# A change to a kernel

A Trainium2 kernel in raw Bass. Each change is traced through the code before it is run; then its result is given, and at the end why.

## The inputs

From the reference program:

~~~python
D_MODEL = 2048
BATCH = 1
SEQ = 256
DEPTH = 1
GLA_HEADS = 4
GLA_DK = 256
GLA_DV = 512
GLA_GATE_RANK = 16
GLA_GATE_TEMP = 16.0
GLA_CHUNK = 64
DSA_HEADS = 16
DSA_HEAD_DIM = 128
IDX_HEADS = 16
IDX_DIM = 64
DSA_TOPK = 256
DSA_QBLOCK = 128
MEM_LEN = 256
XATTN_HEADS = 4
XATTN_HEAD_DIM = D_MODEL // XATTN_HEADS
PEER_HEADS = 8
PEER_NKEYS = 128
PEER_NEXPERTS = PEER_NKEYS * PEER_NKEYS
PEER_KEY_DIM = 256
PEER_HALF = PEER_KEY_DIM // 2
PEER_TOPK = 16
PEER_BLOCK = 64
ROPE_THETA = 10000.0
RMS_EPS = 1e-6
IN_WIDTHS = (
    GLA_HEADS * GLA_DK,
    GLA_HEADS * GLA_DK,
    GLA_HEADS * GLA_DV,
    GLA_HEADS * GLA_DV,
    GLA_GATE_RANK,
    DSA_HEADS * DSA_HEAD_DIM,
    DSA_HEAD_DIM,
    DSA_HEAD_DIM,
    IDX_HEADS * IDX_DIM,
    IDX_DIM,
    IDX_HEADS,
    D_MODEL,
    D_MODEL,
)
IN_DIM = sum(IN_WIDTHS)
kernel_name = "hybrid_gla_dsa_peer_block"
_drawn_inputs = setup_inputs
def setup_inputs(seed: int = 0) -> dict:
    key = jax.random.key(seed)
    ks = jax.random.split(key, 24)
    f32 = jnp.float32
    D = D_MODEL
    L = DEPTH
    def nrm(k, shape, scale):
        return jax.random.normal(k, shape, f32) * scale
    def gain(k, shape):
        return 1.0 + 0.02 * jax.random.normal(k, shape, f32)
    return {
        "x": nrm(ks[0], (BATCH, SEQ, D), 1.0),
        "mem": nrm(ks[1], (BATCH, MEM_LEN, D), 1.0),
        "positions": jnp.broadcast_to(jnp.arange(SEQ, dtype=jnp.int32), (BATCH, SEQ)),
        "norm_mix_g": gain(ks[2], (L, D)),
        "w_in": nrm(ks[3], (L, D, IN_DIM), D ** -0.5),
        "gla_gate_w2": nrm(ks[4], (L, GLA_GATE_RANK, GLA_HEADS * GLA_DK), GLA_GATE_RANK ** -0.5),
        "gla_gate_b": nrm(ks[5], (L, GLA_HEADS * GLA_DK), 0.1),
        "gla_head_norm_g": gain(ks[6], (L, GLA_HEADS, GLA_DV)),
        "w_proj_gla": nrm(ks[7], (L, GLA_HEADS * GLA_DV, D), (GLA_HEADS * GLA_DV) ** -0.5),
        "w_proj_dsa": nrm(ks[8], (L, DSA_HEADS * DSA_HEAD_DIM, D), (DSA_HEADS * DSA_HEAD_DIM) ** -0.5),
        "w_out": nrm(ks[9], (L, D, D), D ** -0.5),
        "norm_x_g": gain(ks[10], (L, D)),
        "norm_mem_g": gain(ks[11], (L, D)),
        "w_xq": nrm(ks[12], (L, D, XATTN_HEADS * XATTN_HEAD_DIM), D ** -0.5),
        "w_xk": nrm(ks[13], (L, D, XATTN_HEADS * XATTN_HEAD_DIM), D ** -0.5),
        "w_xv": nrm(ks[14], (L, D, XATTN_HEADS * XATTN_HEAD_DIM), D ** -0.5),
        "w_xo": nrm(ks[15], (L, XATTN_HEADS * XATTN_HEAD_DIM, D), (XATTN_HEADS * XATTN_HEAD_DIM) ** -0.5),
        "norm_ffn_g": gain(ks[16], (L, D)),
        "peer_wq": nrm(ks[17], (L, D, PEER_HEADS * PEER_KEY_DIM), D ** -0.5),
        "peer_sub_keys": nrm(ks[18], (L, PEER_HEADS, 2, PEER_NKEYS, PEER_HALF), PEER_HALF ** -0.5),
        "peer_u": nrm(ks[19], (L, PEER_NEXPERTS, D), D ** -0.5),
        "peer_v": nrm(ks[20], (L, PEER_NEXPERTS, D), 0.5),
        "norm_final_g": gain(ks[21], (D,)),
    }
def setup_inputs(seed=0):
    import zlib
    import numpy as np
    out = dict(_drawn_inputs(seed))
    spreads = {}
    factors = {'gla_head_norm_g': 2.787,
     'norm_x_g': 4.819,
     'norm_mem_g': 3.886,
     'norm_final_g': 7.622,
     'norm_ffn_g': 5.867}
    for name, (base, spread) in spreads.items():
        noise = np.random.default_rng([zlib.crc32(name.encode()), seed]).standard_normal(out[name].shape)
        drawn = base * np.exp(spread * noise) if base else spread * noise
        out[name] = jnp.asarray(drawn.astype(out[name].dtype))
    for name, factor in factors.items():
        out[name] = (out[name] * factor).astype(out[name].dtype)
    return out
~~~

## The kernel

This version passes the check below. Parts that the changes do not touch are left out, as marked.

~~~python
from contextlib import ExitStack, contextmanager
import numpy as np
import concourse.bass as bass
from concourse import mybir
F32 = mybir.dt.float32
F32R = mybir.dt.float32r
BF16 = mybir.dt.bfloat16
I32 = mybir.dt.int32
U32 = mybir.dt.uint32
ALU = mybir.AluOpType
ACT = mybir.ActivationFunctionType
AX = mybir.AxisListType
P = 128
T = 256
TT = T // P
D = 2048
KT = D // P
CH = 256
UQ = 4
UK = KT // UQ
# ... lines 21 to 23 left out
DSA_H, DH, IDX_H, IDX_D = 16, 128, 16, 64
TOPK = min(256, T // 4)
# ... lines 26 to 32 stand in the diff
EARLY = LATE[0]
# ... lines 34 to 49 stand in the diff
COLS_BY_VECTOR = 3
COLS = 6
ROWS_HELD = 2
MADE_AHEAD = 8
UNITS_A_GROUP = 7
# ... lines 55 to 69 left out
XV = WO + 4
XQ = XV + 4
XO = XQ + 4
PQ = XO + 4
END = PQ + 4
LEVELS = (64, 32, 16, 8, 4, 2, 1)
C_IDENT = 0
C_MASK = P
# ... lines 78 to 106 left out
        self.eng, self.sem, self.apart, self.base, self.n = eng, sem, apart, 0, 0
# ... lines 108 to 111 left out
        for ins in steps:
# ... lines 113 to 137 left out
def hybrid_block(nc, a):
    ctx = ExitStack()
    sems = {}
    def sem(name):
        if name not in sems:
            sems[name] = ctx.enter_context(nc.semaphore(name))
        return sems[name]
    base = (nc.sbuf_base + 63) // 64 * 64
    K = 1024
    def sb(name, shape, at, dt=F32):
        return nc.alloc_sbuf_tensor_at("b_" + name, [P] + list(shape), dt, offset=base + int(at))[:]
    RAW, HI, LO, ACTV, ATTN, HT, SCR, MRG, WRK, SML = (0, 32 * K, 48 * K, 64 * K, 96 * K, 128 * K, 144 * K, 160 * K,
# ... lines 150 to 201 left out
    hN = sb("hN", [TT, D], WRK)
    xnN = sb("xnN", [TT, D], HT)
    skN = sb("skN", [2 * PEER_H, P], MRG)
    skT = sb("skT", [2 * PEER_H, P], MRG + 8 * K)
    qp = sb("qp", [2, 2, T], MRG)
    sims = sb("sims", [GROUPS, 2, NKEYS], SCR)
    R = MRG + 4 * K
    sc2 = sb("sc2", [2, NKEYS], R + K)
# ... lines 210 to 229 stand in the diff
    consts = sb("consts", [C_END], SML)
    s1 = SML + 4 * ((C_END + 7) // 8 * 8)
# ... lines 232 to 242 left out
    turned = sb("turned", [3, T], SML + 4 * C_MASK)
    chosen = sb("chosen", [2, PTOP, PTOP], R + 2 * K)
    idx_all = sb("idx_all", [GROUPS * PTOP], s1 + 9 * K, U32)
# ... lines 246 to 258 left out
    gsum = sb("gsum", [8], s2 + 96)
    stat = sb("stat", [8], s2 + 128)
    gelu = sb("gelu", [PTOP], s2 + 288)
    isel_late = sb("isel_late", [2, PTOP], s2 + 480)
    dots = sb("dots", [EARLY * PTOP], s1 + 10 * K + 64)
# ... lines 264 to 268 left out
    ident = consts[:, C_IDENT:C_IDENT + P]
# ... lines 270 to 273 left out
    bank = [nc.alloc_psum_tensor(f"bank{n}", [P, 512], F32)[:] for n in range(8)]
# ... lines 275 to 279 left out
    units_used = sem("units_used")
    bank_free = [sem(f"bank_free{c}") for c in range(2)]
    def unit(p, c, q=0):
        return 8 * p + 4 * c + q
# ... lines 284 to 300 left out
    def multiply(pe, p, c, hi, lo, tokens_out=False, operand=None, behind=None):
# ... lines 302 to 323 left out
    def multiply_twin(pe, p, c, both, tokens_out=False, before=None, behind={}):
        wait(pe, bank_free[c], p)
        for q in range(UQ):
# ... lines 327 to 331 left out
            for wide in (True, False):
                if not wide and not tokens_out:
                    pe.wait_ge(w_split, unit(p, c, q) + 1)
                for n in range(2):
                    cols = slice(n * P, (n + 1) * P)
                    for k in range(UK):
                        kt = UK * q + k
                        first, last = q == 0 and k == 0, q == UQ - 1 and k == UK - 1
# ... lines 340 to 354 left out
    def evacuating(eng, split, p, evac, last=False):
# ... lines 356 to 381 left out
    def norm_scale(dve, link, tag, src, row, quarters=range(4)):
# ... lines 383 to 396 left out
    def operand_high(act, tag, src, hi):
        for q in range(4):
            if tag in NORMED:
                normed(act, tag, q + 1)
            act.activation(hi[:, 4 * q:4 * q + 4], src[:, 4 * q:4 * q + 4], ACT.Copy).then_inc(sem("operand_high"), 1)
# ... lines 402 to 404 left out
    def operand_low(eng, tag, src, hi, lo, pool=False, quarters=range(4)):
# ... lines 406 to 427 left out
    TURNED = ("x", "mem")
    def turn_in(pe, tag, src, steps=range(8)):
        before = nth(TURNED, tag, 8)
        for j in steps:
            wait(pe, sem("copied_in"), before + j - 3 if j > 3 else 0)
# ... lines 433 to 437 left out
    def copy_in(act, tag, dst, steps=range(8)):
        before = nth(TURNED, tag, 8)
        for j in steps:
# ... lines 441 to 453 stand in the diff
        if o < COLS_KEPT:
            return oct_kept[:, o]
        if o < COLS_KEPT + COLS_ASIDE:
            return oct_aside[:, o - COLS_KEPT]
        o -= COLS_KEPT + COLS_ASIDE
        return oct_ring[:, o] if o < COLS_RINGED else oct_kept[:, o - COLS_RINGED]
    def make_oct_cols(eng, o, done):
        for m in range(UNIT):
            at = P + UNIT * o + m
            ins = eng.tensor_scalar(oct_cols(o)[:, m], consts[:, C_IOTA:], turned[:, 1, at:at + 1], None, ALU.is_equal)
        ins.then_inc(sem(done), 1)
    def places(count, first, grow):
        place, back = [], []
        size = first
        for n in range(count):
            size += n in grow
# ... lines 470 to 477 stand in the diff
        return v_raw[tile_place[n // 2]][:, n % 2 * VCOLS:(n % 2 + 1) * VCOLS]
    def routes_in(g):
        extra = GROUPS - EARLY - 2
# ... lines 481 to 496 stand in the diff
        else:
            with eng.Fori(lo, hi) as i:
                body(i)
    FIRST_DQ, LAST_DQ = 2 * DQ, 2 * GB - 1
# ... lines 501 to 508 stand in the diff
    block = ctx.enter_context(nc.Block())
    @block.sync
    def _(sp):
        apart = Apart(sp, w_split)
        for half in range(2):
            d = slice(half * D // 2, (half + 1) * D // 2)
            sp.dma_start(xN[:, :, d], a["x"][0, :, d].rearrange("(t p) d -> p t d", p=P)).then_inc(sem(f"x_landed{half}"), 16)
        for dst, name, w in ((0, "i_k", IDX_D), (IDX_D, "i_k", IDX_D), (P, "d_k", DH), (2 * P, "d_v", DH), (3 * P, "i_w", IDX_H),
                             (3 * P + IDX_H, "g_low", RANK)):
# ... lines 518 to 521 left out
        def stream(first, lo, hi, w, col=0):
# ... lines 523 to 530 left out
        with sp.Fori(0, GLA_H) as h:
            load_pair(sp, apart, h * 3 + GL, [(w_in, h * DK + COL[n]) for n in ("g_q", "g_k")])
            load_pair(sp, apart, h * 3 + GL + 1, [(w_in, h * DV + COL["g_v"] + c * CH) for c in range(2)])
            load_pair(sp, apart, h * 3 + GL + 2, [(w_in, h * DV + COL["g_r"] + c * CH) for c in range(2)])
# ... lines 535 to 549 stand in the diff
        sp.wait_ge(sem("v_split"), 2 * NKEYS)
        sp.dma_start(gfin, a["norm_final_g"].partition_broadcast(P)).then_inc(sem("final_gain_landed"), 16)
        for t in range(TT):
            for n in range(4):
                sp.wait_ge(sem("out_ready"), 4 * t + n + 1)
                sp.dma_start(a["out"][0, t * P:(t + 1) * P, n * 512:(n + 1) * 512], hN[:, t, n * 512:(n + 1) * 512]
                             ).then_inc(sem("out_stored"), 16)
        sp.wait_ge(sem("out_stored"), 16 * TT * 4)
    @block.gpsimd
    def _(pool):
        apart = Apart(pool, sem("keep_ready"))
        def drop_hidden(out, in_, fill, done):
            pool.affine_select(out=out[:, 0:P], in_=in_[:, 0:P], compare_op=ALU.is_ge, fill=fill, base=0,
                               pattern=[[-1, P]], channel_multiplier=1)
            pool.affine_select(out=out[:, P:3 * P], in_=in_[:, P:3 * P], compare_op=ALU.is_ge, fill=fill, base=P,
                               pattern=[[-1, T]], channel_multiplier=1).then_inc(done, 1)
# ... lines 566 to 579 left out
        for t in range(TT):
            pool.dma_start(xnN[:, t], a["norm_ffn_g"][0].partition_broadcast(P)).then_inc(sem("ffn_gain_landed"), 16)
        u_rows = a["peer_u"][0]
        def gather_rows(g):
            pool.wait_ge(sem("routed"), g + 1)
            for k in range(PTOP):
# ... lines 586 to 628 stand in the diff
        for dst, src in ((gain_rows[G_MIX:G_X], a["norm_mix_g"][0].rearrange("(k p) -> k p", p=P)),
                         (gain_rows[G_X:G_MEM], a["norm_x_g"][0].rearrange("(k p) -> k p", p=P)),
# ... lines 631 to 635 left out
            act.dma_start(dst, src).then_inc(sem("gains_landed"), 16)
# ... lines 637 to 642 left out
        act.activation(stat[:, 0:2], gsum[:, 0:2], ACT.Sqrt, scale=1.0 / D, bias=const(EPSC)).then_inc(sem("x_root"), 1)
        copy_in(act, "x", hT, range(5, 8))
        act.wait_ge(sem("gains_turned"), 1)
        act.activation(gains, bank[7][:, 0:G_ROWS], ACT.Copy).then_inc(sem("gains_ready"), 1)
# ... lines 647 to 651 left out
        def swap_halves(src, w, done):
# ... lines 653 to 655 left out
            ins.then_inc(done, 1)
# ... lines 657 to 664 left out
        act.activation(low_rows, rows[:, :, DH + IDX_H:], ACT.Copy).then_inc(sem("small_copied"), 1)
# ... lines 666 to 718 left out
        def gate_step(first, gate_evac=sigmoid_gate):
# ... lines 720 to 730 left out
        act.activation(ge, ge, ACT.Exp, scale=-1.0).then_inc(sem("gate_exp"), 1)
# ... lines 732 to 838 left out
        for h in range(XH):
            def evac(p, c, h=h):
                multiplied(act, p, c)
                wait(act, sem("cross_scored"), h - 1)
                act.activation(qx[:, h % 2, 2 * c:2 * c + 2], proj[c], ACT.Copy).then_inc(bank_free[c], 1)
# ... lines 844 to 855 left out
        def turned_rows(i):
            for t in range(TT):
                act.wait_ge(sem("rows_turned"), 2 * i + t + 1)
                b = bank[2 + t]
                act.activation(scr[:, 2 * t:2 * t + 2].rearrange("p k t -> p (k t)"), b, ACT.Square,
                               accum_out=gsum[:, 4 * t + i:4 * t + i + 1])
                act.activation(hN[:, t, i * 512:(i + 1) * 512], b, ACT.Copy).then_inc(sem("h_rows"), 1)
# ... lines 863 to 875 left out
        def sims_out(j):
            act.wait_ge(sem("peer_scored"), j + 1)
            i, c = divmod(j, 2)
# ... lines 879 to 887 stand in the diff
            wait(act, sem("peer_scored"), j - 1)
            act.activation(qp[:, c], proj[c], ACT.Copy).then_inc(bank_free[c], 1)
        def peer_high(j, quarters):
            split_high(act, PQ + j // 2, j % 2, quarters)
        def gate_exp(g):
            act.wait_ge(sem("routed"), g + 1)
            act.activation(stat[:, 4:5], cv[:, 0:1], ACT.Copy, scale=-1.0).then_inc(sem("best_negated"), 1)
            act.wait_ge(sem("best_negated"), g + 1)
            act.activation(gates_all[:, g * PTOP:(g + 1) * PTOP], cv, ACT.Exp, bias=stat[:, 4:5],
# ... lines 897 to 904 stand in the diff
                at = UNIT * u + k
# ... lines 906 to 916 stand in the diff
                wait(act, sem("unit_spread"), u - ROWS_HELD + 1)
            apart_hot(distance(row, 0, u), distance(col_at(u), 1, u))
            act.activation(col_at(u), col_at(u), ACT.Relu, scale=-1.0, bias=1.0).then_inc(sem("cols_by_act"), 1)
            apart_hot(act.activation(row_ahead[:, u] if u < MADE_AHEAD else row, row, ACT.Relu, scale=-1.0, bias=1.0))
        def make_unit(u):
            row = row_hot[:, u % ROWS_HELD]
            if u >= MADE_AHEAD:
                mark_unit(u)
            else:
                wait(act, sem("unit_spread"), u - ROWS_HELD + 1)
            src = row_ahead[:, u] if u < MADE_AHEAD else row
            for k in range(UNIT):
                at = UNIT * u + k
# ... lines 930 to 933 left out
        def turn_over(n, tables):
            act.wait_ge(sem("tables_in_bank"), n + 1)
            lo, hi = tables
            act.activation(turned[:, lo:hi, 0:P], bank[0][:, 0:(hi - lo) * P].rearrange("p (n t) -> p n t", n=hi - lo), ACT.Copy
                           ).then_inc(sem("tables_turned"), 1)
            act.wait_ge(sem("tables_turned"), n + 1)
# ... lines 940 to 950 stand in the diff
            act.wait_ge(sem("dotted"), hi)
            return act.activation(w_all[:, lo:hi], dots[:, lo:hi], ACT.Gelu_apprx_tanh)
        def value_high(n):
            act.wait_ge(*landed(v_landed, tile_place, n // 2))
            if n >= 2:
                act.wait_ge(sem("v_high_used"), n - 1)
                act.wait_ge(sem("v_split"), n - 1)
            act.activation(v_hi[:, n % 2], raw_half(n), ACT.Copy).then_inc(sem("v_high"), 1)
# ... lines 959 to 966 stand in the diff
        act.wait_ge(sem("row_summed"), 1)
        act.activation(stat[:, 0:2], stat[:, 0:2], ACT.Sqrt, scale=1.0 / D, bias=const(EPSC)).then_inc(sem("row_root"), 1)
# ... lines 969 to 978 left out
            peer_out(j)
# ... lines 980 to 992 stand in the diff
                for u in range(3, MADE_AHEAD):
                    mark_unit(u)
        expert_gelu(0, PEER_H * PTOP).then_inc(sem("gelu_ready"), 1)
        turn_over(1, (2, 3))
# ... lines 997 to 1009 stand in the diff
        expert_gelu(EARLY * PTOP - 4, EARLY * PTOP).then_inc(sem("gelu_ready"), 1)
        turn_over_octets(3, (2, 3))
        for o in range(OCTETS):
            copy_octet(o)
        act.wait_ge(sem("spread_copied"), UNITS)
        weights_high(0)
        for n in range(STEPS):
            value_high(n)
            if n % PER_BATCH == 2 and n // PER_BATCH + 1 < NKEYS // BATCH:
                weights_high(n // PER_BATCH + 1)
            for m in late_at(n - 2):
# ... lines 1021 to 1029 stand in the diff
    @block.tensor
    def _(pe):
        pe.wait_ge(sem("consts_landed"), 16)
        for half in range(2):
            pe.wait_ge(sem(f"x_landed{half}"), 16)
            turn_in(pe, "x", xN, range(4 * half, 4 * half + 4))
        pe.wait_ge(sem("gains_landed"), 16 * 7)
        pe.transpose(bank[7][:, 0:G_ROWS], gain_rows[0:G_ROWS], ident[0:G_ROWS, 0:G_ROWS]).then_inc(sem("gains_turned"), 1)
# ... lines 1038 to 1133 left out
        def gla_head(h):
# ... lines 1135 to 1160 left out
            for e in range(4):
                b, o = bank[6 + e // 2], (e % 2) * T
                pe.matmul(b[:, o:o + T], vg[:, 0, e * P:(e + 1) * P], attn[:, 0:2], start=True, stop=False,
                          skip_group_check=True)
                mm = pe.matmul(b[:, o + P:o + T], vg[:, 1, e * P:(e + 1) * P], attn[:, 2], start=False, stop=True,
                               skip_group_check=True)
# ... lines 1167 to 1189 left out
        def run(first, lo, hi, both, tokens_out=False):
# ... lines 1191 to 1288 left out
        def turn_tables(n, tables, t, copied):
            wait(pe, sem("spread_copied"), copied)
# ... lines 1291 to 1294 left out
        def spread_unit(u):
            if u >= 2:
                pe.wait_ge(sem("spread_copied"), u - 1)
            pe.wait_ge(sem("cols_by_act"), u + 1)
            pe.wait_ge(sem("rows_by_act"), u + 1)
            for k in range(UNIT):
                mm = pe.matmul(bank[u % 2][:, k:UNIT * P:UNIT], col_at(u)[:, k], row_hot[:, u % ROWS_HELD, k], start=True,
                               stop=True)
# ... lines 1303 to 1324 stand in the diff
            for n in range(4 * BATCH):
                if n % PER_BATCH == 0:
# ... lines 1327 to 1341 stand in the diff
        pe.wait_ge(sem("routed"), PEER_H)
        turn_tables(0, (isel_all[:, 0], isel_all[:, 1]), 0, 0)
# ... lines 1344 to 1347 left out
        for u in range(HALF):
            spread_unit(u)
        pe.wait_ge(sem("weights_ready"), 2)
# ... lines 1351 to 1365 stand in the diff
        link = Chain(dve, sem("vector_step"), Apart(dve, sem("ones_ready")))
        dve.memset(ones, 1.0).then_inc(sem("ones_ready"), 1)
        for half in range(2):
            dve.wait_ge(sem(f"x_landed{half}"), 16)
# ... lines 1370 to 1401 left out
        def rope(src, n, cos_t, sin_t, out, done, bank_done=None):
# ... lines 1403 to 1407 left out
            dve.tensor_tensor(out, rot[:, 0:n], swap[:, 0:n], ALU.add).then_inc(done, 1)
# ... lines 1409 to 1511 left out
        link(dve.scalar_tensor_tensor(out=gz.rearrange(flat), in0=gz.rearrange(flat), scalar=0.0, in1=ge.rearrange(flat),
                                      op0=ALU.min, op1=ALU.subtract))
# ... lines 1514 to 1521 left out
        def gla_head(h):
# ... lines 1523 to 1540 left out
            def levels_added(lo, hi):
                for lev in range(lo, hi):
# ... lines 1543 to 1548 left out
                    src = b[:, 0:T].rearrange("p (b i) -> p b i", b=2)
# ... lines 1550 to 1623 left out
        def values_out(p, c):
            at = (2 * (p - XV) + c) * CH
# ... lines 1626 to 1672 left out
            evacuating(dve, split_low, XO + i, lambda p, c, i=i: residual_added(p, c, i))
            residual_low(dve, i)
# ... lines 1675 to 1682 stand in the diff
                 *[dve.match_replace(rest, v[:, 0:8], src, TAKEN) for v, i, src, rest in rows])
            step(*[dve.max(v[:, 8:16], rest) for v, i, src, rest in rows])
            step(*[dve.max_index(i[:, 8:16], v[:, 8:16], rest) for v, i, src, rest in rows])
# ... lines 1686 to 1688 left out
        def route(g, between=lambda: None):
# ... lines 1690 to 1693 left out
            at = slice(g * PTOP, (g + 1) * PTOP)
# ... lines 1695 to 1707 left out
            dve.scalar_tensor_tensor(out=idx_all[:, at], in0=isel[:, 0], scalar=float(NKEYS), in1=isel[:, 1],
                                     op0=ALU.mult, op1=ALU.add).then_inc(sem("routed"), 1)
        def normalize(lo, hi):
            dve.wait_ge(sem("gate_exped"), hi)
            link(dve.reciprocal(gate_parts[:, lo:hi], gate_sums[:, lo:hi]))
            gates = gates_all[:, lo * PTOP:hi * PTOP].rearrange("p (g k) -> p g k", k=PTOP)
# ... lines 1714 to 1721 stand in the diff
            def next_dot():
# ... lines 1723 to 1731 left out
            if g == 0:
                dve.wait_ge(sem("sims_ready"), PEER_H)
# ... lines 1734 to 1737 left out
        def weigh(lo, hi):
            dve.wait_ge(sem("gelu_ready"), 1 if lo == 0 else 2)
            at, twice = slice(lo * PTOP, hi * PTOP), slice(lo * PTOP + EARLY_PAIRS, hi * PTOP + EARLY_PAIRS)
            if lo > 0:
                dve.tensor_tensor(w_all[:, twice], w_all[:, at], gates_all[:, at], ALU.mult)
            dve.tensor_tensor(w_all[:, at], w_all[:, at], gates_all[:, at], ALU.mult).then_inc(sem("weights_ready"), 1)
        def weigh_late(g):
            dve.wait_ge(sem("gelu_ready"), g - EARLY + 3)
# ... lines 1746 to 1752 stand in the diff
                                        turned[:, 2, at:at + 1], ALU.is_equal, ALU.mult)
            ins.then_inc(sem("rows_by_vector"), 1)
        def value_low(n):
            dve.wait_ge(sem("v_high"), n + 1)
            if n == 2:
                dve.wait_ge(sem("seeded"), 2)
            if n >= 4:
                dve.wait_ge(sem("v_used"), n - 3)
# ... lines 1761 to 1768 stand in the diff
            if kind == 1 and k == 0:
                weigh_late(g)
# ... lines 1771 to 1787 stand in the diff
            steps = 0
# ... lines 1789 to 1797 left out
        dve.tensor_reduce(stat[:, 0:2], gsum.rearrange("p (t n) -> p t n", t=TT), AX.X, ALU.add).then_inc(sem("row_summed"), 1)
# ... lines 1799 to 1801 left out
        dve.reciprocal(stat[:, 2:4], stat[:, 0:2]).then_inc(sem("row_scaled"), 1)
# ... lines 1803 to 1812 left out
        done = 0
# ... lines 1814 to 1834 left out
        for n in range(STEPS):
            if n % PER_BATCH == 3 and n // PER_BATCH + 1 < NKEYS // BATCH:
                weights_low(n // PER_BATCH + 1)
# ... lines 1838 to 1856 stand in the diff
GLA_PER = 8
# ... lines 1858 to 1871 left out
~~~

## The check

Each version is built for the chip and then run in the instruction-level simulator with its race detector on. The run must end, and the outputs must be finite and agree with the reference within bounds. A version can fail by a data race, a semaphore race, a deadlock, NaN or inf, wrong values, a read of memory that it has not written, or a refusal by the build. The simulator fills memory that was never written with NaN and refuses most reads of bytes that still belong to an earlier tile.

## Change 1, to the kernel above

~~~diff
--- before.py
+++ after.py
@@ -26,7 +26,8 @@
 XH, XD = 4, D // 4
 PEER_H, NKEYS, PTOP = 8, 128, 16
 GROUPS = TT * PEER_H
-RING = 8
+RING = 6
+RING_IN_QUERIES = 4
 BATCH = 2
 VCOLS = D // 2
 LATE = tuple(range(GROUPS - 4, GROUPS))
@@ -34,16 +35,16 @@
 STEPS = 2 * NKEYS
 PER_BATCH = 2 * BATCH
 LATE_ROWS = 2 * PTOP * len(LATE)
-LATE_ALONE = (1, 6, 11, 16, 21, 26, 31)
-LATE_PAIRED = (33, 36, 38, 41, 43, 46, 48, 51, 53, 56, 58)
-TILES_GROW = {48: 24}
-ROWS_GROW = {len(LATE_ALONE): 8, 18: 16, 19: 16}
+LATE_FROM = 2
+LATE_SPAN = STEPS - 10
+ROWS_GROW = {18: 8, 36: 16, 37: 16}
 UNIT = 4
-UNITS = T // UNIT
-HALF = UNITS // 2
+SHARED = P // 2
+HALF = P // UNIT
+OCTETS = SHARED // UNIT
+UNITS = HALF + OCTETS
 EARLY_PAIRS = (EARLY - PEER_H) * PTOP
 assert 2 * EARLY_PAIRS == P
-OCTETS = HALF // 2
 COLS_KEPT = 4
 COLS_ASIDE = 4
 COLS_RINGED = 6
@@ -210,20 +211,25 @@
     cand = sb("cand", [PTOP, PTOP], R + 2 * K)
     cand2 = sb("cand2", [PTOP, PTOP], R + 3 * K)
     u_ring = sb("u_ring", [RING, D], ACTV)
-    spread = sb("spread", [TT, NKEYS, P], RAW)
-    late_row = [sb(f"late_row{n}", [D], at) for n, at in enumerate((SML + 4 * C_MASK, RAW, RAW + 72 * K, RAW + 8 * K))]
-    late_sum = sb("late_sum", [D], RAW + 64 * K)
+    xn_late = sb("xn_late", [D], RAW + 120 * K)
+    spread = sb("spread", [NKEYS, P], RAW)
+    spread_shared = sb("spread_shared", [NKEYS, SHARED], RAW + 64 * K)
+    late_row = [sb(f"late_row{n}", [D], at) for n, at in enumerate((RAW + 96 * K, RAW + 112 * K, SML + 4 * C_MASK, RAW, RAW + 8 * K,
+                                                                   RAW + 64 * K))]
+    folded = sb("folded", [D], RAW + 96 * K)
+    squared = sb("squared", [D], SCR + 8 * K)
     row_hot = sb("row_hot", [ROWS_HELD, UNIT, NKEYS], MRG)
     row_ahead = sb("row_ahead", [MADE_AHEAD, UNIT, NKEYS], SCR, BF16)
-    col_ahead = [sb(f"col_ahead{n}", [UNIT, NKEYS], WRK + (8 + 2 * n) * K) for n in range(MADE_AHEAD - 4)]
+    col_ahead = [sb(f"col_ahead{n}", [UNIT, NKEYS], RAW + (112 + 2 * n) * K) for n in range(MADE_AHEAD - 4)]
     col_ring = sb("col_ring", [COLS, UNIT, NKEYS], MRG + 4 * K)
     oct_rows = sb("oct_rows", [ROWS_HELD, UNIT, NKEYS], MRG)
     oct_kept = sb("oct_kept", [COLS_KEPT, UNIT, NKEYS], SCR)
     oct_aside = sb("oct_aside", [COLS_ASIDE, UNIT, NKEYS], HT)
     oct_ring = sb("oct_ring", [COLS_RINGED, UNIT, NKEYS], MRG + 4 * K)
-    e_hi = sb("e_hi", [2, BATCH, T], MRG, F32R)
-    e_lo = sb("e_lo", [2, BATCH, T], MRG + 4 * K, F32R)
-    v_raw = [sb(f"v_raw{n}", [D], at) for n, at in enumerate((HT, WRK + 8 * K, MRG + 8 * K, RAW + 80 * K))]
+    e_parts = sb("e_parts", [2, BATCH, 3 * P], MRG, F32R)
+    E_HI, E_LO, E_SHARED = slice(0, P), slice(P, 2 * P), slice(2 * P, 3 * P)
+    E_SHARED_HI, E_SHARED_LO = slice(2 * P, 2 * P + SHARED), slice(2 * P + SHARED, 3 * P)
+    v_raw = [sb(f"v_raw{n}", [D], at) for n, at in enumerate((HT + 8 * K, RAW + 104 * K, HT, MRG + 8 * K))]
     v_hi = sb("v_hi", [2, VCOLS], SCR, F32R)
     v_lo = [sb(f"v_lo{n}", [VCOLS], at, F32R) for n, at in enumerate((SCR + 8 * K, SCR + 12 * K, WRK, WRK + 4 * K))]
     gfin = sb("gfin", [D], HT)
@@ -441,13 +447,13 @@
             act.wait_ge(sem("turned_in"), before + j + 1)
             act.activation(dst[:, 2 * j:2 * j + 2], bank[2 + j % 4].rearrange("p (k t) -> p k t", k=2),
                            ACT.Copy).then_inc(sem("copied_in"), 1)
-    def row_place_of(g, k):
-        return k % (RING // 2) if g == 0 else k % RING
-    def row_landed(g, k):
-        s = row_place_of(g, k)
-        if g == 0:
-            return u_landed[s], 16 * (k // (RING // 2) + 1)
-        return u_landed[s], 16 * ((PTOP // (RING // 2) if s < RING // 2 else 0) + (g - 1) * 2 + k // RING + 1)
+    FIRST_WIDE = PTOP + RING_IN_QUERIES
+    row_slot = [n % RING_IN_QUERIES if n < FIRST_WIDE else (n - FIRST_WIDE + RING_IN_QUERIES) % RING for n in range(EARLY * PTOP)]
+    def row_landed(n):
+        return u_landed[row_slot[n]], 16 * row_slot[:n + 1].count(row_slot[n])
+    def row_before(n):
+        same = [m for m in range(n) if row_slot[m] == row_slot[n]]
+        return same[-1] if same else None
     def col_at(u):
         return col_ahead[u - 4] if 4 <= u < MADE_AHEAD else col_ring[:, 2 + u % (COLS - 2)]
     def oct_cols(o):
@@ -470,8 +476,8 @@
             place.append(n if n < first else size - 1 if n in grow else place[n - size])
             back.append(size)
         return place, back
-    tile_place, tile_back = places(NKEYS, 3, TILES_GROW)
-    row_place, row_back = places(LATE_ROWS, 1, ROWS_GROW)
+    tile_place, tile_back = places(NKEYS, 4, {})
+    row_place, row_back = places(LATE_ROWS, 3, ROWS_GROW)
     def landed(sems, place, n):
         return sems[place[n]], 16 * place[:n + 1].count(place[n])
     def raw_half(n):
@@ -481,16 +487,12 @@
         if extra == 0 or g < 3:
             return [r for r in (g + 2,) if r < GROUPS]
         return list(range(g + 2, g + 3 + extra)) if g == 3 else [r for r in (g + 2 + extra,) if r < GROUPS]
-    def weights_of(b, x):
-        return x[:, b % 2].rearrange("p i (a t) -> p i a t", a=TT), spread[:, :, b * BATCH:(b + 1) * BATCH].rearrange(
-            "p a i t -> p i a t")
+    def weights_of(b):
+        keys, e = slice(b * BATCH, (b + 1) * BATCH), e_parts[:, b % 2]
+        return ((spread[:, keys], e[:, :, E_HI], e[:, :, E_LO]),
+                (spread_shared[:, keys], e[:, :, E_SHARED_HI], e[:, :, E_SHARED_LO]))
     def late_at(n):
-        ahead = LATE_ALONE + LATE_PAIRED
-        first, rest = ahead[-1] + 2, LATE_ROWS - len(ahead)
-        span = STEPS - 2 * PER_BATCH - 2 - first
-        if n < first:
-            return [ahead.index(n)] if n in ahead else []
-        return [m for m in range(len(ahead), LATE_ROWS) if first + span * (m - len(ahead)) // rest == n]
+        return [m for m in range(LATE_ROWS) if LATE_FROM + LATE_SPAN * m // LATE_ROWS == n]
     def over(eng, lo, hi, body):
         if hi - lo == 1:
             body(lo)
@@ -501,8 +503,8 @@
     def chunk_in(s, lo, hi):
         return not isinstance(s, int) or lo <= s <= hi
     u_landed = [sem(f"u_landed{s}") for s in range(RING)]
-    v_landed = [sem(f"v_landed{s}") for s in range(4)]
-    late_landed = [sem(f"late_landed{s}") for s in range(4)]
+    v_landed = [sem(f"v_landed{s}") for s in range(len(v_raw))]
+    late_landed = [sem(f"late_landed{s}") for s in range(len(late_row))]
     w_in = a["w_in"][0]
     def square(name):
         return a[name][0]
@@ -535,15 +537,14 @@
         gated(GA, "gate_a", square("w_proj_gla"))
         for first, name in ((XK, "w_xk"), (WO, "w_out"), (XV, "w_xv"), (XQ, "w_xq"), (XO, "w_xo"), (PQ, "peer_wq")):
             stream(first, 0, 4, square(name))
-        sp.wait_ge(sem("unit_spread"), HALF + 2 * (COLS_KEPT + COLS_ASIDE))
-        sp.wait_ge(sem("seeded"), 1)
+        sp.wait_ge(sem("dotted"), EARLY * PTOP)
         v_rows = a["peer_v"][0]
         for j in range(NKEYS):
             if j == 2:
+                sp.wait_ge(sem("unit_spread"), HALF + COLS_KEPT + COLS_ASIDE)
+            if j == 3:
                 sp.wait_ge(sem("unit_spread"), UNITS)
-            if j in TILES_GROW:
-                sp.wait_ge(sem("e_split"), TILES_GROW[j])
-            elif j >= 3:
+            if j >= 4:
                 sp.wait_ge(sem("v_split"), 2 * (j - tile_back[j]) + 2)
             where, count = landed(v_landed, tile_place, j)
             sp.dma_start(v_raw[tile_place[j]], v_rows[j * P:(j + 1) * P]).then_inc(where, 16)
@@ -586,43 +587,48 @@
                 at = g * PTOP + k
                 if at == 0:
                     pool.wait_ge(units_used, unit(PQ, 0))
-                if at == PTOP + RING // 2:
+                if at == FIRST_WIDE:
                     pool.wait_ge(units_used, unit(END, 0))
-                if g == 0 and k >= RING // 2 or g == 1 and k < RING // 2:
-                    pool.wait_ge(sem("dotted"), at - RING // 2 + 1)
-                elif g > 1 or g == 1 and k >= RING:
-                    pool.wait_ge(sem("dotted"), at - RING + 1)
-                s = row_place_of(g, k)
+                before = row_before(at)
+                if before is not None:
+                    pool.wait_ge(sem("dotted"), before + 1)
+                s = row_slot[at]
                 pool.indirect_dma_start(u_ring[:, s], None, u_rows,
                                         bass.IndirectOffsetOnAxis(ap=idx_all[:, at:at + 1], axis=0)
                                         ).then_inc(u_landed[s], 16)
+        def late_rows(lo, hi):
+            pool.wait_ge(sem("dotted"), EARLY * PTOP)
+            for m in range(lo, hi):
+                g, kind, k = LATE[m // (2 * PTOP)], m // PTOP % 2, m % PTOP
+                if m in ROWS_GROW:
+                    pool.wait_ge(sem("e_split"), ROWS_GROW[m])
+                elif m >= 3:
+                    pool.wait_ge(sem("late_used"), m - row_back[m] + 1)
+                where, count = landed(late_landed, row_place, m)
+                pool.indirect_dma_start(late_row[row_place[m]], None, (u_rows, a["peer_v"][0])[kind],
+                                        bass.IndirectOffsetOnAxis(ap=idx_all[:, g * PTOP + k:g * PTOP + k + 1], axis=0)
+                                        ).then_inc(where, 16)
         def pool_cols():
             pool.wait_ge(sem("tables_turned"), 3)
+            pool.wait_ge(sem("seeded"), 1)
             pool.wait_ge(sem("unit_spread"), MADE_AHEAD)
             pool.wait_ge(sem("dotted"), EARLY * PTOP - 4)
             for o in range(COLS_BY_VECTOR, OCTETS):
                 if o == COLS_KEPT + COLS_ASIDE:
+                    late_rows(0, 2)
                     pool.wait_ge(sem("unit_spread"), HALF)
                     pool.wait_ge(sem("routed"), GROUPS)
                 if o >= COLS_KEPT + COLS_ASIDE + COLS_RINGED:
-                    pool.wait_ge(sem("unit_spread"), HALF + 2 * (o - COLS_KEPT - COLS_ASIDE - COLS_RINGED + 1))
+                    pool.wait_ge(sem("unit_spread"), HALF + o - COLS_KEPT - COLS_ASIDE - COLS_RINGED + 1)
                 make_oct_cols(pool, o, "cols_by_pool")
         for g in range(EARLY):
             gather_rows(g)
         pool_cols()
+        pool.memset(hN[0:SHARED, 1], 0.0).then_inc(sem("late_cleared"), 1)
         pool.wait_ge(sem("rows_by_vector"), OCTETS)
         pool.wait_ge(sem("cols_by_pool"), OCTETS - COLS_BY_VECTOR)
         pool.wait_ge(sem("gate_exped"), GROUPS)
-        for m in range(LATE_ROWS):
-            g, kind, k = LATE[m // (2 * PTOP)], m // PTOP % 2, m % PTOP
-            if m in ROWS_GROW:
-                pool.wait_ge(sem("e_split"), ROWS_GROW[m])
-            elif m >= 1:
-                pool.wait_ge(sem("late_used"), m - row_back[m] + 1)
-            where, count = landed(late_landed, row_place, m)
-            pool.indirect_dma_start(late_row[row_place[m]], None, (u_rows, a["peer_v"][0])[kind],
-                                    bass.IndirectOffsetOnAxis(ap=idx_all[:, g * PTOP + k:g * PTOP + k + 1], axis=0)
-                                    ).then_inc(where, 16)
+        late_rows(2, LATE_ROWS)
     @block.scalar
     def _(act):
         act.dma_start(consts, a["consts"]).then_inc(sem("consts_landed"), 16)
@@ -879,9 +885,18 @@
             if j == 0:
                 act.wait_ge(sem("row_scaled"), 1)
             view = bank[2 + c].rearrange("p (s t n) -> p s t n", s=2, t=TT)
-            for t in range(TT):
-                ins = act.activation(sims[:, t * PEER_H + j], view[:, :, t], ACT.Copy, scale=stat[:, 2 + t:3 + t])
+            act.activation(sims[:, j], view[:, :, 0], ACT.Copy, scale=stat[:, 2:3])
+            for n in range(2):
+                src, dst = slice(n * SHARED, (n + 1) * SHARED), slice(c * SHARED, (c + 1) * SHARED)
+                ins = act.activation(sims[dst, PEER_H + 4 * n + i], view[src, :, 1], ACT.Copy, scale=stat[src, 3:4])
             ins.then_inc(sem("sims_ready"), 1)
+        def pack_rows():
+            act.wait_ge(units_used, unit(END, 0))
+            act.wait_ge(sem("rows_normed"), 1)
+            for n in range(2):
+                act.activation(xn_late[n * SHARED:(n + 1) * SHARED], xnN[SHARED:P, 1], ACT.Copy).then_inc(sem("rows_packed"), 1)
+            act.wait_ge(sem("rows_packed"), 2)
+            act.activation(xnN[SHARED:P, 1], xnN[0:SHARED, 1], ACT.Copy).then_inc(sem("rows_packed"), 1)
         def peer_out(j):
             i, c = divmod(j, 2)
             multiplied(act, PQ + i, c)
@@ -897,8 +912,7 @@
                            accum_out=gate_sums[:, g:g + 1]).then_inc(sem("gate_exped"), 1)
         def copy_unit(u):
             act.wait_ge(sem("unit_spread"), u + 1)
-            t, at = divmod(UNIT * u, P)
-            act.activation(spread[:, t, :, at:at + UNIT], bank[u % 2].rearrange("p (i t) -> p i t", t=UNIT), ACT.Copy).then_inc(sem("spread_copied"), 1)
+            act.activation(spread[:, :, UNIT * u:UNIT * (u + 1)], bank[u % 2].rearrange("p (i t) -> p i t", t=UNIT), ACT.Copy).then_inc(sem("spread_copied"), 1)
         apart_hot = Chain(act, sem("hot_step"), Apart(act, sem("consts_landed")))
         def distance(out, table, u):
             for k in range(UNIT):
@@ -906,11 +920,9 @@
                 ins = act.activation(out[:, k], consts[:, C_IOTA:], ACT.Abs, scale=-1.0, bias=turned[:, table, at:at + 1])
             return ins
         def copy_octet(o):
-            act.wait_ge(sem("unit_spread"), HALF + 2 * o + 2)
-            for h in range(2):
-                at = 2 * UNIT * o + UNIT * h
-                act.activation(spread[:, 1, :, at:at + UNIT], bank[2 * (o % 2) + h].rearrange("p (i t) -> p i t", t=UNIT), ACT.Copy
-                               ).then_inc(sem("spread_copied"), 1)
+            act.wait_ge(sem("unit_spread"), HALF + o + 1)
+            act.activation(spread_shared[:, :, UNIT * o:UNIT * (o + 1)], bank[2 + o % 2].rearrange("p (i t) -> p i t", t=UNIT),
+                           ACT.Copy).then_inc(sem("spread_copied"), 1)
         def mark_unit(u):
             row = row_hot[:, u % ROWS_HELD]
             if u >= MADE_AHEAD:
@@ -940,11 +952,10 @@
         def turn_over_octets(n, tables):
             act.wait_ge(sem("tables_in_bank"), n + 1)
             lo, hi = tables
-            view = bank[0][:, 0:(hi - lo) * P].rearrange("p (n o h m) -> p n o h m", n=hi - lo, h=2, m=UNIT)
+            view = bank[0][:, 0:(hi - lo) * P].rearrange("p (n t) -> p n t", n=hi - lo)
             for h in range(2):
-                part = slice(h * EARLY_PAIRS, (h + 1) * EARLY_PAIRS)
-                ins = act.activation(turned[part, lo:hi, P:P + P // 2].rearrange("p n (o m) -> p n o m", m=UNIT),
-                                     view[part, :, :, h], ACT.Copy)
+                part = slice(h * SHARED, (h + 1) * SHARED)
+                ins = act.activation(turned[part, lo:hi, P:P + SHARED], view[part, :, part], ACT.Copy)
             ins.then_inc(sem("tables_turned"), 1)
             act.wait_ge(sem("tables_turned"), n + 1)
         def expert_gelu(lo, hi):
@@ -959,8 +970,9 @@
         def weights_high(b):
             if b >= 2:
                 act.wait_ge(sem("v_used"), PER_BATCH * (b - 1))
-            hi, w = weights_of(b, e_hi)
-            act.activation(hi, w, ACT.Copy).then_inc(sem("e_high"), 1)
+            for w, hi, lo in weights_of(b):
+                ins = act.activation(hi, w, ACT.Copy)
+            ins.then_inc(sem("e_high"), 1)
         peer_high(1, (0,))
         turned_rows(3)
         peer_high(1, (1, 2))
@@ -980,13 +992,13 @@
         sims_out(6)
         peer_out(7)
         sims_out(7)
+        pack_rows()
         for g in range(8):
             for r in routes_in(g):
                 gate_exp(r)
             if g == 5:
                 act.wait_ge(sem("routed"), PEER_H)
                 turn_over(0, (0, 2))
-                act.wait_ge(sem("seeded"), 1)
                 for u in range(3):
                     mark_unit(u)
             if g == 6:
@@ -997,13 +1009,13 @@
         turn_over_octets(2, (0, 2))
         made = 0
         for g in range(8, EARLY):
-            for u in range(made, min(made + (MADE_AHEAD + 4 if g == 8 else UNITS_A_GROUP), UNITS // 2)):
+            for u in range(made, min(made + (MADE_AHEAD + 4 if g == 8 else UNITS_A_GROUP), HALF)):
                 make_unit(u)
                 made = u + 1
             if g < EARLY - 1:
                 for r in routes_in(g):
                     gate_exp(r)
-        copy_unit(UNITS // 2 - 1)
+        copy_unit(HALF - 1)
         for r in routes_in(EARLY - 1):
             gate_exp(r)
         expert_gelu(PEER_H * PTOP, EARLY * PTOP - 4)
@@ -1021,9 +1033,15 @@
                 if m % (2 * PTOP) == PTOP - 1:
                     act.wait_ge(sem("late_used"), m + 1)
                     act.activation(gelu, dots[:, 0:PTOP], ACT.Gelu_apprx_tanh).then_inc(sem("gelu_ready"), 1)
-        for n in (0, 1, 4, 5, 2, 3, 6):
-            act.wait_ge(sem("v_used"), 2 * NKEYS - 1 + n % 4 // 2)
-            ins = act.activation(hN[:, n // 4, n % 4 * 512:(n % 4 + 1) * 512], bank[n], ACT.Square, accum_out=gsum[:, n:n + 1])
+            if n == STEPS - 4:
+                act.wait_ge(sem("late_used"), LATE_ROWS)
+                act.activation(folded[SHARED:P], hN[0:SHARED, 1], ACT.Copy).then_inc(sem("late_folded"), 1)
+        for n in range(4):
+            act.wait_ge(sem("v_used"), 2 * NKEYS - 1 + n // 2)
+            act.activation(folded[0:SHARED, n * 512:(n + 1) * 512], bank[4 + n][SHARED:P], ACT.Copy).then_inc(sem("low_folded"), 1)
+            if n % 2:
+                for m in (n - 1, n):
+                    ins = act.activation(hN[:, 0, m * 512:(m + 1) * 512], bank[m], ACT.Square, accum_out=gsum[:, m:m + 1])
         ins.then_inc(sem("out_squares"), 1)
         act.wait_ge(sem("out_summed"), 1)
         act.activation(stat[:, 6:8], stat[:, 6:8], ACT.Sqrt, scale=1.0 / D, bias=eps).then_inc(sem("out_root"), 1)
@@ -1303,22 +1321,20 @@
             mm.then_inc(sem("unit_spread"), 1)
         def spread_octet(o):
             if o >= 2:
-                pe.wait_ge(sem("spread_copied"), HALF + 2 * (o - 1))
+                pe.wait_ge(sem("spread_copied"), HALF + o - 1)
             if o < COLS_BY_VECTOR:
                 pe.wait_ge(sem("cols_by_vector"), o + 1)
             else:
                 pe.wait_ge(sem("cols_by_pool"), o + 1 - COLS_BY_VECTOR)
             pe.wait_ge(sem("rows_by_vector"), o + 1)
             for m in range(UNIT):
-                for h in range(2):
-                    part = slice(h * EARLY_PAIRS, (h + 1) * EARLY_PAIRS)
-                    mm = pe.matmul(bank[2 * (o % 2) + h][:, m:UNIT * P:UNIT], oct_cols(o)[part, m],
-                                   oct_rows[part, o % ROWS_HELD, m], start=True, stop=True)
-                    if m == UNIT - 1:
-                        mm.then_inc(sem("unit_spread"), 1)
+                mm = pe.matmul(bank[2 + o % 2][:, m:UNIT * P:UNIT], oct_cols(o)[:, m], oct_rows[:, o % ROWS_HELD, m], start=True,
+                               stop=True)
+            mm.then_inc(sem("unit_spread"), 1)
         def seed(banks):
             for n in banks:
-                mm = pe.matmul(bank[n], ident, hN[:, n // 4, n % 4 * 512:(n % 4 + 1) * 512], start=True, stop=False,
+                part = slice(0, P if n < 4 else SHARED)
+                mm = pe.matmul(bank[n], ident[part], hN[part, n // 4, n % 4 * 512:(n % 4 + 1) * 512], start=True, stop=False,
                                skip_group_check=True)
             return mm
         def values(b, last=False):
@@ -1327,15 +1343,15 @@
                     pe.wait_ge(sem("e_split"), b * 2 + n // PER_BATCH + 1)
                 pe.wait_ge(sem("v_high"), b * 4 * BATCH + n + 1)
                 slot, i, v = n // (2 * BATCH), n // 2 % BATCH, n % 2
-                for parts, x, done in (((e_hi, e_lo), v_hi[:, v], "v_high_used"), ((e_hi,), v_lo[n % 4], "v_used")):
+                for parts, x, done in (((E_HI, E_LO, E_SHARED), v_hi[:, v], "v_high_used"),
+                                       ((E_SHARED, E_HI), v_lo[n % 4], "v_used")):
                     if done == "v_used":
                         pe.wait_ge(sem("v_split"), b * 4 * BATCH + n + 1)
-                    for t in range(TT):
-                        for e in parts:
-                            for m in range(2):
-                                mm = pe.matmul(bank[4 * t + 2 * v + m], e[:, slot, i, t * P:(t + 1) * P],
-                                               x[:, m * 512:(m + 1) * 512], start=False,
-                                               stop=(last and n >= 4 * BATCH - 2 and done == "v_used"), skip_group_check=True)
+                    for e in parts:
+                        for m in range(2):
+                            mm = pe.matmul(bank[(4 if e is E_SHARED else 0) + 2 * v + m], e_parts[:, slot, i, e],
+                                           x[:, m * 512:(m + 1) * 512], start=False,
+                                           stop=(last and n >= 4 * BATCH - 2 and done == "v_used"), skip_group_check=True)
                     mm.then_inc(sem(done), 1)
         pe.wait_ge(sem("sims_ready"), PEER_H)
         seed(range(4, 8)).then_inc(sem("seeded"), 1)
@@ -1351,15 +1367,12 @@
         turn_tables(3, (w_all,), 1, HALF)
         for o in range(OCTETS):
             spread_octet(o)
-        pe.wait_ge(sem("spread_copied"), UNITS - 2)
-        seed(range(2))
+            if o == 1:
+                seed(range(2))
         pe.wait_ge(sem("spread_copied"), UNITS)
         seed(range(2, 4)).then_inc(sem("seeded"), 1)
         with pe.Fori(0, NKEYS // (2 * BATCH) - 1) as b:
             values(b)
-        pe.wait_ge(sem("late_used"), LATE_ROWS)
-        for n in range(4):
-            pe.matmul(bank[4 + n], ident, late_sum[:, n * 512:(n + 1) * 512], start=False, stop=False, skip_group_check=True)
         values(NKEYS // (2 * BATCH) - 1, last=True)
     @block.vector
     def _(dve):
@@ -1675,8 +1688,12 @@
         def norm_rows(t):
             if t == 0:
                 dve.wait_ge(sem("ffn_gain_landed"), 16 * TT)
-            link(dve.scalar_tensor_tensor(out=xnN[:, t], in0=hN[:, t], scalar=stat[:, 2 + t:3 + t], in1=xnN[:, t], op0=ALU.mult,
-                                          op1=ALU.mult))
+            ins = dve.scalar_tensor_tensor(out=xnN[:, t], in0=hN[:, t], scalar=stat[:, 2 + t:3 + t], in1=xnN[:, t], op0=ALU.mult,
+                                           op1=ALU.mult)
+            if t == 0:
+                link(ins)
+            else:
+                ins.then_inc(sem("rows_normed"), 1)
         def top16(step, *rows):
             step(*[dve.max(v[:, 0:8], src) for v, i, src, rest in rows])
             step(*[dve.max_index(i[:, 0:8], v[:, 0:8], src) for v, i, src, rest in rows],
@@ -1714,8 +1731,10 @@
             parts = gate_parts[:, lo:hi].unsqueeze(2).broadcast_to([P, hi - lo, PTOP])
             link(dve.tensor_tensor(gates, gates, parts, ALU.mult))
         def dot_row(g, k):
-            dve.wait_ge(*row_landed(g, k))
-            u = u_ring[:, row_place_of(g, k)]
+            if g == PEER_H and k == 0:
+                dve.wait_ge(sem("rows_packed"), 3)
+            dve.wait_ge(*row_landed(g * PTOP + k))
+            u = u_ring[:, row_slot[g * PTOP + k]]
             dve.tensor_tensor_reduce(u, u, xnN[:, g // PEER_H], 1.0, 0.0, ALU.mult, ALU.add, dots[:, g * PTOP + k:g * PTOP + k + 1]
                                      ).then_inc(sem("dotted"), 1)
         def group(g, k=0):
@@ -1746,7 +1765,7 @@
             at = slice(g * PTOP, (g + 1) * PTOP)
             dve.tensor_tensor(w_all[:, at], gelu, gates_all[:, at], ALU.mult).then_inc(sem("weights_ready"), 1)
         def mark_octet_rows(o):
-            dve.wait_ge(sem("unit_spread"), HALF + 2 * max(0, o - ROWS_HELD + 1))
+            dve.wait_ge(sem("unit_spread"), HALF + max(0, o - ROWS_HELD + 1))
             for m in range(UNIT):
                 at = P + UNIT * o + m
                 ins = dve.tensor_scalar(oct_rows[:, o % ROWS_HELD, m], consts[:, C_IOTA:], turned[:, 0, at:at + 1],
@@ -1761,8 +1780,9 @@
             dve.tensor_tensor(v_lo[n % 4], raw_half(n), v_hi[:, n % 2].bitcast(F32), ALU.subtract).then_inc(sem("v_split"), 1)
         def weights_low(b):
             dve.wait_ge(sem("e_high"), b + 1)
-            hi, w = weights_of(b, e_hi)
-            dve.tensor_tensor(weights_of(b, e_lo)[0], w, hi.bitcast(F32), ALU.subtract).then_inc(sem("e_split"), 1)
+            for w, hi, lo in weights_of(b):
+                ins = dve.tensor_tensor(lo, w, hi.bitcast(F32), ALU.subtract)
+            ins.then_inc(sem("e_split"), 1)
         def late_step(m):
             g, kind, k = LATE[m // (2 * PTOP)], m // PTOP % 2, m % PTOP
             row = late_row[row_place[m]]
@@ -1771,17 +1791,15 @@
                 dve.wait_ge(sem("weights_ready"), g - EARLY + 3)
             dve.wait_ge(*landed(late_landed, row_place, m))
             if kind == 0:
-                dve.tensor_tensor_reduce(row, row, xnN[:, 1], 1.0, 0.0, ALU.mult, ALU.add, dots[:, k:k + 1]
+                dve.tensor_tensor_reduce(row, row, xn_late, 1.0, 0.0, ALU.mult, ALU.add, dots[:, k:k + 1]
                                          ).then_inc(sem("late_used"), 1)
                 return
             w = w_all[:, g * PTOP + k:g * PTOP + k + 1]
             dve.wait_ge(sem("late_used"), m)
             if m == PTOP:
-                dve.wait_ge(sem("e_split"), 8)
-                dve.tensor_scalar(late_sum, row, w, None, ALU.mult).then_inc(sem("late_used"), 1)
-            else:
-                dve.scalar_tensor_tensor(out=late_sum, in0=row, scalar=w, in1=late_sum, op0=ALU.mult, op1=ALU.add
-                                         ).then_inc(sem("late_used"), 1)
+                dve.wait_ge(sem("late_cleared"), 1)
+            dve.scalar_tensor_tensor(out=hN[:, 1], in0=row, scalar=w, in1=hN[:, 1], op0=ALU.mult, op1=ALU.add
+                                     ).then_inc(sem("late_used"), 1)
         def peer_low(n):
             split_low(dve, PQ + n // 8, n // 4 % 2, (n % 4,))
         def route_over(g, n, at):
@@ -1838,19 +1856,29 @@
             value_low(n)
             for m in late_at(n):
                 late_step(m)
-        dve.wait_ge(sem("v_used"), 2 * NKEYS)
-        link(dve.tensor_copy(hN[:, 1, 3 * 512:], bank[7]))
-        link(dve.tensor_tensor_reduce(hN[:, 1, 3 * 512:], hN[:, 1, 3 * 512:], hN[:, 1, 3 * 512:], 1.0, 0.0, ALU.mult, ALU.add,
-                                      gsum[:, 7:8]))
+        dve.wait_ge(sem("late_folded"), 1)
+        link(dve.tensor_tensor(hN[SHARED:P, 1], hN[SHARED:P, 1], folded[SHARED:P], ALU.add))
+        for half in range(2):
+            dve.wait_ge(sem("low_folded"), 2 * half + 2)
+            for n in (2 * half, 2 * half + 1):
+                c = slice(n * 512, (n + 1) * 512)
+                ins = dve.tensor_tensor(hN[0:SHARED, 1, c], folded[0:SHARED, c], bank[4 + n][0:SHARED], ALU.add)
+            link(ins)
+            c = slice(half * D // 2, (half + 1) * D // 2)
+            ins = dve.tensor_tensor_reduce(squared[:, c], hN[:, 1, c], hN[:, 1, c], 1.0, 0.0, ALU.mult, ALU.add,
+                                           gsum[:, 4 + half:5 + half])
+        link(ins)
         dve.wait_ge(sem("out_squares"), 1)
-        dve.tensor_reduce(stat[:, 6:8], gsum.rearrange("p (t n) -> p t n", t=TT), AX.X, ALU.add).then_inc(sem("out_summed"), 1)
+        dve.tensor_reduce(stat[:, 6:7], gsum[:, 0:4], AX.X, ALU.add)
+        dve.tensor_reduce(stat[:, 7:8], gsum[:, 4:6], AX.X, ALU.add).then_inc(sem("out_summed"), 1)
         dve.wait_ge(sem("out_root"), 1)
         link(dve.reciprocal(stat[:, 0:2], stat[:, 6:8]))
         dve.wait_ge(sem("final_gain_landed"), 16)
         for t in range(TT):
             for n in range(4):
                 c = slice(n * 512, (n + 1) * 512)
-                dve.scalar_tensor_tensor(out=hN[:, t, c], in0=bank[4 * t + n], scalar=stat[:, t:t + 1], in1=gfin[:, c],
+                dve.scalar_tensor_tensor(out=hN[:, t, c], in0=(hN[:, 1, c] if t else bank[n]), scalar=stat[:, t:t + 1],
+                                         in1=gfin[:, c],
                                          op0=ALU.mult, op1=ALU.mult).then_inc(sem("out_ready"), 1)
     ctx.close()
 DSA_PER = 14
~~~

### Trace

1. The hunks, in order.
- Constants: RING 6, RING_IN_QUERIES 4, late schedule, HALF = 32, OCTETS = 16, UNITS = 48.
- Buffers: `xn_late`, `spread`, `spread_shared`, six `late_row`, `folded`, `squared`, `col_ahead`, `e_parts`, four `v_raw`.
- Helpers: `row_slot`, `row_landed`, `row_before`, `weights_of`, `late_at`, places.
- Sync: waits before the value tiles.
- Pool: ring waits, `late_rows` split in two, `seeded` wait, memset of `hN[0:SHARED, 1]`.
- Act: `sims_out`, `pack_rows`, unit and octet copies, a removed `seeded` wait, `late_folded`, `low_folded`, squares.
- PE: octets in banks 2 and 3, half seed for banks 4 to 7, `values`, the late-sum matmuls removed.
- Vector: `rows_normed`, dots, split weights, late accumulation, tail.

2. Is the new token layout consistent? `sims_out(j)`, with i, c = divmod(j, 2), puts head 2i+c of second-tile tokens 64n..64n+63 in group 8+4n+i, partitions 64c on. Groups 8..11 therefore hold tokens 0..63 twice, and 12..15 tokens 64..127 twice. `pack_rows` copies the upper half of `xnN[:, 1]` into both halves of `xn_late`, waits `rows_packed` 2, then overwrites that upper half with the lower. `dot_row` waits `rows_packed` 3 at group 8, and late dots use `xn_late`. The layouts agree.

3. Does `pack_rows` stall Act? It waits `units_used` at END and `rows_normed`. The call site of `norm_rows(1)` is left out. `norm_rows` itself, as printed, waits on no gate exponent. The wait can be met if that call precedes Vector work needing `gate_exp`; the printed lines neither show nor contradict this.

4. Ring: row n < 20 uses slot n % 4; n = 20, 21, 22 use 4, 5, 0. Row 22 has predecessor 16 and waits `dotted` 17. Rows 20 and 21 have none and follow the END wait, since slots 4 and 5 occupy RAW+96K..112K. The last row, 191, follows the same `row_before` rule. `row_landed` counts 16 per use of the slot, with one transfer in flight per slot.

5. Can an early late gather read unwritten indices? `late_rows(0, 2)` precedes the Pool's `routed` GROUPS wait. It waits `dotted` 192. `routes_in(8)` gives route 12, so group 12's indices are written on the Vector queue during group 8, before the dots of group 11. The Trainium skill calls the Vector queue strict FIFO, and a completion increment of dot 192 comes after that write. Destinations: RAW+96K is ring slot 4, released by `dotted` 192; RAW+112K is `col_ahead`, released by `unit_spread` MADE_AHEAD earlier in `pool_cols`.

6. Removing Act's `seeded` wait: `col_ahead` formerly lay over `hN[:, 1]`. It is now at RAW+112K..120K, below `xn_late` at 120K. `col_ring` begins its used slots at MRG+8K over `skT`, and `sims_out(7)` already waited `peer_scored` 8. The removal leaves no reader exposed.

7. Value tiles. `dotted` 192 frees HT+8K (`xnN[:, 1]`) and RAW+104K (slot 5). Tile 2 at HT waits 32+8 units, so `oct_aside` (octets 4 to 7) has been read. Tile 3 at MRG+8K waits all 48. Tile j ≥ 4 waits `v_split` 2(j-4)+2, both halves of the tile it replaces. `e_parts` takes 2·2·384·4 = 6144 bytes, below MRG+8K, and starts after `spread_copied` UNITS.

8. Late places: 0, 1, 2 rotate, then row 18 takes RAW. `e_split` 8 covers keys 0..15, exactly 8 KiB at 512 bytes each. Row 36 takes RAW+8K (keys 16..31, `e_split` 16). Row 37 takes `spread_shared`: 8 KiB at 256 bytes is 32 keys, again 16 batches. Row 38 follows row 32 and waits `late_used` 33.

9. Deadlock in the schedule? Row 18 is used at step 2+34 = 36, while `e_split` 8 arrives at n = 27. Row 36 is used at 71, while `e_split` 16 arrives at 59. Row 15 is at 30 and row 16 at 32; Act issues the gelu at n = 32 after `value_high(32)`. Rows 47 and 48 fall at 92 and 94, rows 111 and 112 at 215 and 217. Row 127 is at 246, and Act's `late_used` 128 wait is at n = 252. No cycle appears.

10. Octets. `turn_over_octets` reads `view[part, :, part]`, taking the pair rows of copy h with the columns of half h; the full 128-row matmul sums both heads. Octet o waits HALF+o-1 copies for bank 2+o%2. Does `seed(range(2))` at o = 1 overwrite bank 0 too soon? `turn_tables(3, ..., HALF)` waited 32 copies. `mark_octet_rows` reads `turned[:, 2]`, which comes from bank 0, and PE waits its `rows_by_vector`; Vector's `tables_turned` wait is left out, so that edge is not fully visible. `seed(range(2, 4))` waits all copies.

11. The half seed: `ident[0:64]` by `hN[0:64, 1]` gives residual rows 0..63 and zeros in 64..127 of banks 4 to 7. `E_SHARED` holds hi in the first 64 columns and lo in the rest, multiplied by both value parts, so the two output halves add to the full product. Removing the late-sum matmuls is matched by accumulation in `hN[:, 1]`: its lower half is cleared after `seeded` 1, its upper half still holds the residual, and row 16 waits `late_cleared`.

12. Tail. `late_folded` follows `late_used` 128; `folded` overlies late row place 0, already consumed. For n = 0, 1 Act waits `v_used` 255 (step 254, the last v = 0), so banks 0, 1, 4, 5 are final; n = 2, 3 wait 256. Vector reads banks 4 and 5 after `low_folded` 2, when Act has left them; Act next touches 0, 1, then 6. `squared` covers `v_lo[0]` and `v_lo[1]`, last read at steps 252 and 253. The squares overwrite `v_lo[2]` after 255 and `v_lo[3]` after 256.

13. Sums and operands. gsum columns 0..3 and 4..5 are each written before their reduction, through `out_squares` and `link(ins)`. The `folded` plus bank add has one PSUM input; the `folded` plus `hN` add starts both SBUF inputs at partition 64. `gfin` lands at HT after `v_split` 256, when tile buffer 2 is finished.

14. No printed line yields a fault. The riskiest new access is the early gather of `late_rows(0, 2)` before the `routed` wait, closed by `pool.wait_ge(sem("dotted"), EARLY * PTOP)` with route 12 in group 8. The unseen site of `norm_rows(1)` is the remaining risk. The forecast is a pass.

Verdict before the run: it passes the check (chance of passing: 78 in 100).

### Result

The version passed the check. It also gave the right result on a Trainium2 chip.

## Why change 1 passed

A near version deadlocked:

~~~text
DeadlockException: Deadlock detected!
simulate(): machine quiescent with 14 timeline(s) still parked — deadlock:
  Core 0: DVE waits for PL, PL waits for DVE.
  The program has branches, so an instruction said to be still to come may never run.
  Core 0: DVE is stuck at I-20061 (EventSemaphore, just before kernel.py:1801): late_landed4 (Sem127) is 0 and must be >= 16. PL I-2687 (DMACopy, kernel.py:608) would add 16, but comes 1 instruction after I-2686, where PL is stuck; 18 more instructions would add to it.
[cut]
~~~

From that version to this one:

~~~diff
--- before.py
+++ after.py
@@ -38,5 +38,5 @@
 LATE_FROM = 2
 LATE_SPAN = STEPS - 10
-ROWS_GROW = {16: 8, 19: 16, 20: 16}
+ROWS_GROW = {18: 8, 36: 16, 37: 16}
 UNIT = 4
 SHARED = P // 2
~~~

The easiest break was the schedule of late rows that reuse spent parts of `spread` and `spread_shared`. Rows listed in `ROWS_GROW` make Pool wait on `e_split`. Vector raises that count in `weights_low`, and the same Vector queue later waits for the row in `late_step`. The rule comes from the code: the promised `e_split` count must be reached no later than the step of the row's use, since within a step `weights_low` stands before `late_step`.

With `weights_low` at `n % PER_BATCH == 3`, count 8 comes at step 27 and count 16 at step 59. `late_at` puts row m at 2 + 246m // 128. Rows 18, 36 and 37 are used at steps 36, 71 and 73, all later. Each part is also spent: 8 batches free 16 keys, 8 KiB of `spread`; 16 batches free the next 8 KiB of it and 32 keys, 8 KiB, of `spread_shared`.

In the near version, row 19 waited for count 16 but is used at step 38. Vector stops there, 21 steps before step 59, where it would raise that count. The message fits: `late_landed4` is 0, place 4 belongs first to row 19, and rows 25, 31, up to 127 are the "18 more". That Pool's I-2686 is the `e_split` wait is likely; the message does not name its semaphore. The changed line `ROWS_GROW = {18: 8, 36: 16, 37: 16}` removes this.

The trace in hindsight. Step 9 decided it: "Row 36 is used at 71, while `e_split` 16 arrives at 59" is the very margin the near version lacked. Step 8 supplied the places and counts. Neither gave the step at which row 37 is used, which is 73.



Step 9 assumes that batch 0's `weights_low` ran before the step loop, in left-out lines. Step 5 places route 12 in group 8 although the body of `group` is left out. Steps 3 and 10 said openly that the call of `norm_rows(1)` and Vector's `tables_turned` wait are not printed.

The pass shows that the first did not hang and that the simulator saw no race at the second; the right result on the chip agrees. Step 14 ranked the early gather as riskiest; the near run points to the `ROWS_GROW` counts instead.

To carry over. When a change alters which late transfer reuses memory that the consuming engine itself releases, compute for each such transfer the step that raises the awaited count and the step that first uses the data. The release must come earlier on that engine's queue.
